# A change to a kernel

A Trainium2 kernel in Tile for eight cores. Each change is traced through the code before it is run; then its result is given, and at the end why.

## The inputs

From the reference program:

~~~python
D_MODEL = 1024
BATCH = 1
SEQ = 512
DEPTH = 2
HEAD_DIM = 64
SC_WIDTH = 512
SC_TAPS = 3
DA_HEADS = 8
DA_WIDTH = DA_HEADS * HEAD_DIM
DA_PAIRS = ((128, 1), (512, 4), (2048, 16))
CC_WIDTH = 512
CC_TAPS = 31
SB_HEADS = 8
SB_WIDTH = SB_HEADS * HEAD_DIM
BLOCK_Q = 128
D_FF = 2816
FFN_TAPS = 3
REL_BUCKETS = 32
REL_MAX_DIST = 2048
EPS = 1e-6
N_EVEN = (DEPTH + 1) // 2
N_ODD = DEPTH // 2
EVEN_IN = 3 * SC_WIDTH + 3 * DA_WIDTH
EVEN_MIX = SC_WIDTH + DA_WIDTH
ODD_IN = 2 * CC_WIDTH + 3 * SB_WIDTH
ODD_MIX = CC_WIDTH + SB_WIDTH
kernel_name = "hybrid_shortconv_dilated_conformer_stickbreak"
_drawn_inputs = setup_float32
def setup_float32(seed: int = 0) -> dict:
    key = jax.random.key(0)
    ks = jax.random.split(key, 20)
    nrm = lambda k, shape, scale: jax.random.normal(k, shape, jnp.float32) * scale
    return {
        "x": nrm(ks[0], (BATCH, SEQ, D_MODEL), 1.0),
        "norm_g": 1.0 + nrm(ks[1], (DEPTH, 4, D_MODEL), 0.05),
        "rel_bias": nrm(ks[2], (REL_BUCKETS, DA_HEADS), 0.5),
        "w_in_even": nrm(ks[3], (N_EVEN, D_MODEL, EVEN_IN), D_MODEL ** -0.5),
        "w_out_even": nrm(ks[4], (N_EVEN, EVEN_MIX, D_MODEL), EVEN_MIX ** -0.5),
        "w_sc": nrm(ks[5], (N_EVEN, SC_TAPS, SC_WIDTH), SC_TAPS ** -0.5),
        "w_in_odd": nrm(ks[6], (N_ODD, D_MODEL, ODD_IN), D_MODEL ** -0.5),
        "w_out_odd": nrm(ks[7], (N_ODD, ODD_MIX, D_MODEL), ODD_MIX ** -0.5),
        "w_cc": nrm(ks[8], (N_ODD, CC_TAPS, CC_WIDTH), CC_TAPS ** -0.5),
        "b_cc": nrm(ks[9], (N_ODD, CC_WIDTH), 0.02),
        "ln_cc_g": 1.0 + nrm(ks[10], (N_ODD, CC_WIDTH), 0.05),
        "ln_cc_b": nrm(ks[11], (N_ODD, CC_WIDTH), 0.02),
        "w_up": nrm(ks[12], (DEPTH, D_MODEL, 2 * D_FF), D_MODEL ** -0.5),
        "w_ffn_conv": nrm(ks[13], (DEPTH, FFN_TAPS, D_FF), FFN_TAPS ** -0.5),
        "b_ffn_conv": nrm(ks[14], (DEPTH, D_FF), 0.02),
        "w_down": nrm(ks[15], (DEPTH, D_FF, D_MODEL), D_FF ** -0.5),
    }
def setup_float32(seed=0):
    import zlib
    import numpy as np
    out = dict(_drawn_inputs(seed))
    spreads = {}
    factors = {'b_cc': 3.66, 'ln_cc_b': 7.483, 'b_ffn_conv': 3.616}
    for name, (base, spread) in spreads.items():
        noise = np.random.default_rng([zlib.crc32(name.encode()), seed]).standard_normal(out[name].shape)
        drawn = base * np.exp(spread * noise) if base else spread * noise
        out[name] = __import__('jax').numpy.asarray(drawn.astype(out[name].dtype))
    for name, factor in factors.items():
        out[name] = (out[name] * factor).astype(out[name].dtype)
    return out
def setup_inputs():
    return {k: jnp.asarray(v).astype(jnp.bfloat16) for k, v in setup_float32(0).items()}
~~~

## The kernel

This version passes the check below.

~~~python
import math
import ml_dtypes
import numpy as np
import concourse.bass as bass
import concourse.tile as tile
from concourse import masks, mybir
BF = mybir.dt.bfloat16
F32 = mybir.dt.float32
ACT = mybir.ActivationFunctionType
ALU = mybir.AluOpType
AX = mybir.AxisListType
GROUPS = [list(range(8))]
P = 128
S = 512
RW = 64
EPS = 1e-6
NEG = -1e30
WT = (128, 128, 96)
def input_shard_spec():
    ax = ("core_a", "core_b", "hbm")
    return {
        "rel_bias": (None, ax),
        "w_sc": (None, None, ax),
        "w_cc": (None, None, ax),
        "b_cc": (None, ax),
        "w_ffn_conv": (None, None, ax),
        "b_ffn_conv": (None, ax),
    }
def _bias_table():
    d = 511 - np.arange(640)
    dd = np.maximum(d, 1).astype(np.float32)
    large = 16 + (np.log(dd / np.float32(16)) / np.float32(math.log(128)) * np.float32(16)).astype(np.int32)
    large = np.minimum(large, 31)
    b = np.where(d < 16, d, large)
    cnt = (d <= 128).astype(int) + (d % 4 == 0) + (d % 16 == 0)
    ok = (d >= 0) & (cnt > 0)
    t = np.zeros((34, 640), np.float32)
    for x in range(640):
        if ok[x]:
            t[b[x], x] = 1.0
            hi = np.float32(ml_dtypes.bfloat16(math.log(cnt[x])))
            t[32, x] = hi
            t[33, x] = math.log(cnt[x]) - hi
        else:
            t[32, x] = NEG
    return t.astype(ml_dtypes.bfloat16)
def kernel(tc: tile.TileContext, ins: dict, outs: list) -> None:
    nc = tc.nc
    V, A, G, T, SY = nc.vector, nc.scalar, nc.gpsimd, nc.tensor, nc.sync
    x_in = ins["x"][0]
    out = outs[0][0]
    pid = SY.partition_id()
    def gate(dma, after):
        tc.add_manual_dep(
            dma.ins,
            after.ins.name,
            mybir.DependencyInfo(mybir.DependencyClass.Sync, mybir.DependencyReason.DATA),
            reason="gate",
        )
    with tc.manual_schedule(), tc.sbuf_pool(name="cst", bufs=1) as cst, tc.sbuf_pool(name="wk", bufs=1) as wk, tc.sbuf_pool(
        name="wbig", bufs=4
    ) as wbig, tc.psum_pool(name="acc", bufs=6) as acc, tc.psum_pool(name="aux", bufs=2) as aux:
        def ps(pool, shape=(P, S), dt=F32):
            return pool.tile(list(shape), dt, tag="b", name="psb")
        early_cm = tc.sbuf_pool(name="early", bufs=1)
        early = early_cm.__enter__()
        xt = []
        for i in range(4):
            t = early.tile([P, 1024], BF, name=f"x{i}")
            SY.dma_start(out=t[:], in_=x_in[i * P : (i + 1) * P, :])
            xt.append(t)
        rb34 = early.tile([34, 1], BF, name="rb34")
        V.memset(rb34[:], 1.0)
        zer = cst.tile([P, S], BF, name="zer")
        V.memset(zer[:], 0.0)
        epst = cst.tile([P, 1], F32, name="epst")
        V.memset(epst[:], EPS)
        scr = cst.tile([P, 1], F32, name="scr")
        gsc = cst.tile([1, 1], BF, name="gsc")
        avg = cst.tile([RW, RW], BF, name="avg")
        V.memset(avg[:], 1.0 / 512)
        rowsB = early.tile([P, P], BF, name="rowsB")
        V.memset(rowsB[:], 0.0)
        G.dma_start(out=rb34[0:32, :], in_=ins["rel_bias"][:, :])
        oh = early.tile([34, 640], BF, name="oh")
        tab = nc.inline_tensor(_bias_table(), name="biastab")
        G.dma_start(out=oh[:], in_=tab[:])
        rowsA = early.tile([8, P], BF, name="rowsA")
        G.dma_start(out=rowsA[:], in_=ins["norm_g"][0, 0].rearrange("(n p) -> n p", p=P))
        def preload(f):
            A.activation(scr[:], epst[:], f)
        preload(ACT.Sqrt)
        wie = early.tile([P, 8, 3, 2, RW], BF, name="wie")
        wsrc = ins["w_in_even"][0].rearrange("(k p) (h m r c) -> p k h m r c", p=P, h=2, m=3, r=8)
        for m in (1, 0, 2):
            for h in (1, 0):
                SY.dma_start(out=wie[:, :, m, h, :], in_=wsrc[:, :, h, m, bass.ds(pid, 1), :].rearrange("p k r c -> p k (r c)"))
        ident = cst.tile([P, P], BF, name="ident")
        masks.make_identity(nc, ident[:])
        flip = cst.tile([P, P], BF, name="flip")
        G.memset(flip[:], 0.0)
        G.affine_select(out=flip[:], in_=flip[:], compare_op=ALU.not_equal, fill=1.0, base=-127, pattern=[[1, P]], channel_multiplier=1)
        wf = ins["w_ffn_conv"]
        bf_ = ins["b_ffn_conv"]
        wcc = ins["w_cc"][0]
        rowl = [
            (rowsB[24:27, 0:64], ins["w_sc"][0]),
            (rowsB[0:6, :], wf[:, :, 0:128].rearrange("l t c -> (l t) c")),
            (rowsB[6:12, :], wf[:, :, 128:256].rearrange("l t c -> (l t) c")),
            (rowsB[12:18, 0:96], wf[:, :, 256:352].rearrange("l t c -> (l t) c")),
            (rowsB[27:42, :].rearrange("i (b c) -> i b c", b=2), wcc[0:30, :].rearrange("(i b) c -> i b c", b=2)),
            (rowsB[42:43, 0:64], wcc[30:31, :]),
        ]
        for t in range(3):
            rowl.append((rowsB[18 + 2 * t : 20 + 2 * t, 0 : WT[t]], bf_[:, t * 128 : t * 128 + WT[t]]))
        for h in range(2):
            rowl.append((rowsB[43:44, h * 64 : h * 64 + 64], ins["b_cc"][:, :]))
        rowl.append((rowsB[44:52, 0:64], ins["ln_cc_g"][0].rearrange("(r c) -> r c", c=64)))
        rowl.append((rowsB[52:60, 0:64], ins["ln_cc_b"][0].rearrange("(r c) -> r c", c=64)))
        for o_, i_ in rowl[:6]:
            G.dma_start(out=o_, in_=i_)
        def warm(tl, n):
            for _ in range(n):
                T.matmul(tl[:, 0:S], lhsT=zer[:, 0:P], rhs=zer[:], start=True, stop=True, skip_group_check=True)
        wz = ps(aux)
        warm(wz, 9)
        gc0 = early.tile([P, 8], BF, name="gc0")
        bp = ps(aux, (P, 5))
        bh = early.tile([P, 10], BF, name="bh")
        bvh = early.tile([10, P], BF, name="bvh")
        bdr = nc.dram_tensor("bias_rows", [2, 640], BF, kind="Internal")
        def bias_mm():
            for c in range(5):
                T.matmul(bp[:, c : c + 1], lhsT=oh[:, c * P : c * P + P], rhs=rb34[:], start=True, stop=True)
        def bias_row():
            V.tensor_copy(bh[:, 0:5], bp[:])
            V.tensor_sub(bh[:, 5:10], bp[:], bh[:, 0:5])
            pt = ps(aux, (P, 2, P), BF)
            T.transpose(pt[0:10, 0], bh[:], ident[:])
            T.transpose(pt[:, 1, 0:8], rowsA[:], ident[0:8, 0:8])
            V.tensor_copy(bvh[:], pt[0:10, 0])
            V.tensor_copy(gc0[:], pt[:, 1, 0:8])
            SY.dma_start(out=bdr.rearrange("h (c p) -> (h c) p", p=P), in_=bvh[:])
        hT = early.tile([P, 8, S], BF, name="hT")
        ss = early.tile([P, 4], F32, name="xss")
        sd = early.tile([P, 4], F32, name="xsd")
        rs = early.tile([P, 4], F32, name="xrs")
        xns, pts = {}, {}
        def square(i):
            if i == 1:
                sq = early.tile([P, 1024], BF, name="xn", bufs=2)
                V.scalar_tensor_tensor(out=sq[:], in0=xt[i][:], scalar=1.0, in1=xt[i][:], op0=ALU.mult, op1=ALU.mult, accum_out=ss[:, i : i + 1])
            else:
                sq = early.tile([P, 1024], BF, name="xsq")
                A.activation(sq[:], xt[i][:], ACT.Square, accum_out=ss[:, i : i + 1])
        def root(i):
            A.activation(sd[:, i : i + 1], ss[:, i : i + 1], ACT.Sqrt, bias=epst[:], scale=1.0 / 1024)
        def xnorm(i):
            V.reciprocal(rs[:, i : i + 1], sd[:, i : i + 1])
            xns[i] = early.tile([P, 1024], BF, name="xn", bufs=2)
            V.tensor_scalar(out=xns[i][:], in0=xt[i][:], scalar1=rs[:, i : i + 1], scalar2=None, op0=ALU.mult)
        def xtrans(i):
            pts[i] = ps(acc, (P, 8, P), BF)
            for k in range(8):
                T.transpose(pts[i][:, k], xns[i][:, k * P : (k + 1) * P], ident[:])
        def fold(m, eng, k0=0, k1=8):
            w = wie[:, k0:k1, m].rearrange("p k h c -> p k (h c)")
            eng.tensor_tensor(w, w, gc0[:, k0:k1].unsqueeze(2).to_broadcast([P, k1 - k0, P]), op=ALU.mult)
        square(0)
        root(0)
        square(1)
        bias_mm()
        square(2)
        root(1)
        root(2)
        square(3)
        root(3)
        xnorm(0)
        xtrans(0)
        warm(wz, 2)
        xnorm(1)
        bias_row()
        xtrans(1)
        warm(wz, 2)
        xnorm(2)
        xtrans(2)
        warm(wz, 2)
        V.tensor_copy(hT[:, :, 0:P], pts[0][:])
        xnorm(3)
        xtrans(3)
        warm(wz, 1)
        V.tensor_copy(hT[:, :, P : 2 * P], pts[1][:])
        A.activation(hT[:, :, 2 * P : 3 * P], pts[2][:], ACT.Copy)
        fold(1, V, 0, 4)
        fold(1, G, 4, 8)
        V.tensor_copy(hT[:, 0:4, 3 * P :], pts[3][:, 0:4])
        A.activation(hT[:, 4:8, 3 * P :], pts[3][:, 4:8], ACT.Copy)
        preload(ACT.Exp)
        fold(0, V)
        for o_, i_ in rowl[6:]:
            G.dma_start(out=o_, in_=i_)
        fold(2, G)
        xo_b = early.tile([P, S], BF, name="xo_b")
        for h in range(2):
            SY.dma_start(out=xo_b[h * 64 : h * 64 + 64, :], in_=x_in[bass.ds(pid * RW, RW), h * 512 : h * 512 + 512])
        MK = cst.tile([P, S], BF, name="MK")
        G.memset(MK[:], 0.0)
        G.affine_select(out=MK[:], in_=MK[:], compare_op=ALU.is_gt, fill=1.0, base=384, pattern=[[-1, S]], channel_multiplier=1)
        xT = cst.tile([P, S], F32, name="xT")
        G.tensor_copy(xT[:], xo_b[:])
        def load_wout(w):
            t = wbig.tile([P, 8, 1024], BF, tag="big", name="wout")
            src = w.rearrange("(h r p) n -> h p r n", h=2, p=64)
            return t, [
                (lambda h=h, q=q: SY.dma_start(out=t[h * 64 : h * 64 + 64, q * 4 : q * 4 + 4], in_=src[h, :, q * 4 : q * 4 + 4]))
                for q in range(2)
                for h in range(2)
            ]
        def load_up(l):
            t = cst.tile([P, 8, 704], BF, name=f"wup{l}")
            src = ins["w_up"][l].rearrange("(k p) n -> p k n", p=P)
            return t, [
                (
                    lambda h=h, q=q: SY.dma_start(
                        out=t[:, q * 4 : q * 4 + 4, h * 352 : h * 352 + 352],
                        in_=src[:, q * 4 : q * 4 + 4, bass.ds(pid * 352 + h * 2816, 352)],
                    )
                )
                for q in range(2)
                for h in range(2)
            ]
        def load_down(l):
            src = ins["w_down"][l].rearrange("(r c) n -> c r n", c=352)
            ts, fs = [], []
            for t in range(3):
                w = wbig.tile([P, 8, 1024], BF, tag="big", name="wdn")
                for q in range(4):
                    fs.append(
                        lambda w=w, t=t, q=q: SY.dma_start(
                            out=w[0 : WT[t], q * 2 : q * 2 + 2], in_=src[t * 128 : t * 128 + WT[t], q * 2 : q * 2 + 2]
                        )
                    )
                ts.append(w)
            return ts, fs
        def issue(fs, after=None):
            for i, f in enumerate(fs):
                d = f()
                if after is not None:
                    gate(d, after)
        def tick(ap):
            return G.tensor_copy(gsc[:], ap)
        wout0, fs = load_wout(ins["w_out_even"][0])
        issue(fs[0:1])
        Wt = cst.tile([P, 2, S], BF, name="Wt")
        for h in range(2):
            SY.dma_start(out=Wt[:, h], in_=bass.AP(tensor=bdr, offset=h * 640, ap=[[1, P], [1, S]]))
        issue(fs[1:])
        gbc = cst.tile([P, 7, S], BF, name="gbc")
        for h in range(2):
            SY.dma_start(
                out=gbc[h * 64 : h * 64 + 64],
                in_=bass.AP(tensor=ins["norm_g"], offset=1024 + h * 512, ap=[[0, 64], [1024, 7], [1, S]]),
            )
        wup = [None, None]
        wup[0], fs = load_up(0)
        issue(fs)
        recv = {}
        def rtile(name, shape):
            recv[name] = cst.tile(shape, BF, name="r_" + name)
        rtile("ev", [P, 8, RW])
        for l in range(2):
            for t in range(3):
                rtile(f"f{l}{t}", [P, 8, RW])
        for b in range(3):
            for q in range(2):
                rtile(f"h{b}{q}", [P, 8, 4, RW])
        rtile("cc", [RW, 8, RW])
        ydr = cst.tile([P, 8, RW], BF, name="r_yd")
        recv["yd"] = ydr
        def rap(n):
            return recv[n][64:128] if n == "yd" else (recv[n][0:96] if n[0] == "f" and n[-1] == "2" else recv[n][:])
        with tc.collective(replica_groups=GROUPS, shared_outs=[rap(n) for n in recv], sems=len(recv)) as cc:
            semof = {n: cc.sems[i] for i, n in enumerate(recv)}
            def a2a(n, src):
                inc = cc.remote_dma_broadcast_einops(rap(n), src, remote_sem=semof[n], rearrange="R p S f -> S p R f")
                cc.wait_inc(semof[n], inc, acquire=[rap(n)])
            def gather(n, src, pat):
                inc = cc.remote_dma_broadcast_einops(rap(n), src, remote_sem=semof[n], repeat=pat)
                cc.wait_inc(semof[n], inc, acquire=[rap(n)])
            def bcn(ap, n=8):
                return ap.unsqueeze(1).to_broadcast([ap.shape[0], n, RW])
            QO = (3, 2, 1, 0)
            pT = [ps(acc) for _ in range(3)]
            sps = {}
            def inproj(m):
                for k in range(8):
                    T.matmul(pT[m][:], lhsT=wie[:, k, m].rearrange("p h c -> p (h c)"), rhs=hT[:, k, :], start=k == 0, stop=k == 7, skip_group_check=True)
            qT = wk.tile([P, S], BF, name="qT")
            kT = wk.tile([P, S], BF, name="kT")
            vT = wk.tile([P, S], BF, name="vT")
            def biasmm(a):
                N = (a + 1) * P
                sps[a] = ps(acc)
                for h in range(2):
                    T.matmul(sps[a][:, :N], lhsT=flip[:], rhs=Wt[:, h, P * (3 - a) :], start=h == 0, stop=False, skip_group_check=True)
            def qk(a, start):
                N = (a + 1) * P
                T.matmul(sps[a][:, :N], lhsT=qT[64:128, a * P : (a + 1) * P], rhs=kT[64:128, :N], start=start, stop=True, skip_group_check=True)
            inproj(1)
            inproj(0)
            V.tensor_copy(kT[64:128], pT[1][64:128])
            gc = wk.tile([RW, S], F32, name="gc", tag="f", bufs=4)
            A.activation(gc[:], pT[1][0:64], ACT.Copy)
            A.activation(qT[64:128], pT[0][64:128], ACT.Copy, scale=0.125)
            gb = wk.tile([RW, S], F32, name="gb", tag="f", bufs=4)
            A.activation(gb[:], pT[0][0:64], ACT.Copy)
            for a in (3, 2, 1):
                biasmm(a)
            colB = cst.tile([P, 64], F32, name="colB")
            pt = ps(aux, (P, P), BF)
            T.transpose(pt[:], rowsB[:], ident[:])
            V.tensor_copy(colB[:], pt[:, 0:64])
            dsc = cst.tile([RW, 3, RW], BF, name="dsc")
            for t in range(3):
                V.tensor_scalar(out=dsc[:, t], in0=ident[0:64, 0:64], scalar1=colB[0:64, 24 + t : 25 + t], scalar2=None, op0=ALU.mult)
            for a in (3, 2, 1):
                qk(a, False)
            biasmm(0)
            qk(0, False)
            inproj(2)
            early_cm.__exit__(None, None, None)
            ysE = wk.tile([P, 8, RW], BF, name="ysE")
            den = wk.tile([P, 4], F32, name="den")
            nmx = wk.tile([P, 4], F32, name="nmx")
            rdn = wk.tile([P, 4], F32, name="rdn")
            prs = {}
            up = wk.tile([RW, 2 + S], BF, name="up")
            for a in QO:
                N = (a + 1) * P
                V.reduce_max(nmx[:, a : a + 1], sps[a][:, :N], axis=AX.X, negate=True)
                prs[a] = wk.tile([P, S], BF, name="pr", bufs=4)
                A.activation(prs[a][:, :N], sps[a][:, :N], ACT.Exp, bias=nmx[:, a : a + 1], accum_out=den[:, a : a + 1])
            A.activation(vT[64:128], pT[2][64:128], ACT.Copy)
            V.memset(up[:, 0:2], 0.0)
            vr = wk.tile([P, 4, RW], BF, name="vr")
            pv = ps(aux, (P, 4, RW), BF)
            oT = ps(aux)
            def pnorm(a):
                N = (a + 1) * P
                V.reciprocal(rdn[:, a : a + 1], den[:, a : a + 1])
                V.tensor_scalar(out=prs[a][:, :N], in0=prs[a][:, :N], scalar1=rdn[:, a : a + 1], scalar2=None, op0=ALU.mult)
            pps, pts = {}, {}
            def ptrans(a, pr):
                pps[a] = ps(acc, (P, 4, P), BF)
                for b in range(a + 1):
                    T.transpose(pps[a][:, b], pr[:, b * P : (b + 1) * P], ident[:])
            def pevac(a, eng):
                pts[a] = wk.tile([P, 4, P], BF, name="pTs", bufs=4)
                if eng is A:
                    A.activation(pts[a][:, : a + 1], pps[a][:, : a + 1], ACT.Copy)
                else:
                    V.tensor_copy(pts[a][:, : a + 1], pps[a][:, : a + 1])
            def pv_mm(a, oT, vr):
                for b in range(a + 1):
                    T.matmul(oT[64:128, a * P : a * P + P], lhsT=vr[:, b], rhs=pts[a][:, b], start=b == 0, stop=b == a, skip_group_check=True)
            pnorm(3)
            pnorm(2)
            pnorm(1)
            pnorm(0)
            V.tensor_tensor(up[:, 2:], pT[2][0:64], gc[:], op=ALU.mult)
            ptrans(3, prs[3])
            ptrans(2, prs[2])
            for b in range(4):
                T.transpose(pv[:, b], vT[64:128, b * P : (b + 1) * P], ident[64:128, 64:128])
            pevac(3, A)
            V.tensor_copy(vr[:], pv[:])
            ptrans(1, prs[1])
            ptrans(0, prs[0])
            pevac(2, V)
            pevac(1, A)
            pevac(0, V)
            cps = ps(acc)
            for t in range(3):
                T.matmul(cps[0:64, :], lhsT=dsc[:, t], rhs=up[:, t : t + S], start=t == 0, stop=t == 2)
            V.tensor_tensor(ysE[0:64].rearrange("p s f -> p (s f)"), cps[0:64, :], gb[:], op=ALU.mult)
            for a in QO:
                pv_mm(a, oT, vr)
            A.activation(ysE[64:128].rearrange("p s f -> p (s f)"), oT[64:128, :], ACT.Copy)
            a2a("ev", ysE[:])
            preload(ACT.Sqrt)
            pair = cst.tile([P, P], F32, name="pair")
            for a in range(2):
                for b in range(2):
                    G.tensor_copy(pair[a * 64 : a * 64 + 64, b * 64 : b * 64 + 64], ident[a * 64 : a * 64 + 64, a * 64 : a * 64 + 64])
            ge = tick(recv["ev"][0:1, 7, 0:1])
            dff = cst.tile([P, 6, P], BF, name="dff")
            G.tensor_tensor(dff[:], ident[:].unsqueeze(1).to_broadcast([P, 6, P]), colB[:, 12:18].unsqueeze(2).to_broadcast([P, 6, P]), op=ALU.mult)
            late_cm = tc.sbuf_pool(name="late", bufs=1, reuse_waits="tile")
            late = late_cm.__enter__()
            wdn = [None, None]
            wdn[0], fd = load_down(0)
            issue(fd[0:4], ge)
            mixE = ps(aux)
            warm(mixE, 6)
            def rowproj(items, mix=None):
                if mix is None:
                    mix = ps(aux)
                n_k = len(items)
                for i, (l, w) in enumerate(items):
                    for h in range(2):
                        T.matmul(mix[h * 64 : h * 64 + 64, :], lhsT=l, rhs=w[:, h * 512 : h * 512 + 512], start=i == 0, stop=i == n_k - 1, skip_group_check=True)
                return mix
            def rstd(ssv, n):
                sp = ps(aux, (P, 1))
                for i in range(n):
                    T.matmul(sp[:], lhsT=pair[:], rhs=ssv[:, i : i + 1], start=i == 0, stop=i == n - 1)
                sdv = wk.tile([P, 1], F32, name="sd", bufs=4)
                A.activation(sdv[:], sp[:], ACT.Sqrt, bias=epst[:], scale=1.0 / 1024)
                rsv = wk.tile([P, 1], F32, name="rs", bufs=4)
                V.reciprocal(rsv[:], sdv[:])
                return rsv
            def norm_res(mix, j, b, nxt_act):
                wz = ps(acc)
                if b is not None:
                    warm(wz, 2)
                sq = wk.tile([P, S], BF, name="nsq", bufs=2)
                ssv = wk.tile([P, 2], F32, name="ssv", bufs=4)
                A.activation(sq[:], mix[:], ACT.Square, accum_out=ssv[:, 0:1])
                tg = wk.tile([P, S], F32, name="tg", tag="f", bufs=4)
                V.tensor_tensor(tg[:], mix[:], gbc[:, j - 1], op=ALU.mult)
                rsv = rstd(ssv, 1)
                if b is None:
                    xf = []
                    for h in range(2):
                        c = slice(h * 256, h * 256 + 256)
                        xf.append(late.tile([P, 256], BF, name=f"xf{h}"))
                        V.scalar_tensor_tensor(out=xf[h][:], in0=tg[:, c], scalar=rsv[:], in1=xT[:, c], op0=ALU.mult, op1=ALU.add)
                    return xf
                warm(wz, 5)
                ss2 = wk.tile([P, 2], F32, name="ssv", bufs=4)
                for h in range(2):
                    c = slice(h * 256, h * 256 + 256)
                    V.scalar_tensor_tensor(out=xT[:, c], in0=tg[:, c], scalar=rsv[:], in1=xT[:, c], op0=ALU.mult, op1=ALU.add)
                    A.activation(sq[:, c], xT[:, c], ACT.Square, accum_out=ss2[:, h : h + 1])
                xg = wk.tile([P, S], F32, name="xg", tag="f", bufs=4)
                V.tensor_tensor(xg[:], xT[:], gbc[:, j], op=ALU.mult)
                rs2 = rstd(ss2, 2)
                warm(wz, 3)
                hh = wk.tile([P, S], BF, name="hh", bufs=2)
                hs = wk.tile([P, 2, 4, RW], BF, name="hs", bufs=2)
                pth = []
                for q in range(2):
                    c = slice(q * 256, q * 256 + 256)
                    V.tensor_scalar(out=hh[:, c], in0=xg[:, c], scalar1=rs2[:], scalar2=None, op0=ALU.mult)
                    pt = ps(acc, (P, 2, P), BF)
                    pth.append(pt)
                    for j2 in range(2):
                        T.transpose(pt[:, j2], hh[:, q * 256 + j2 * P : q * 256 + j2 * P + P], ident[:])
                    dst = hs[:, q].rearrange("p a f -> p (a f)")
                    if q == 0:
                        V.tensor_copy(dst, pt[:].rearrange("p a f -> p (a f)"))
                    else:
                        A.activation(dst, pt[:].rearrange("p a f -> p (a f)"), ACT.Copy)
                    gather(f"h{b}{q}", hs[:, q], "R p k f -> S p R k f")
                preload(nxt_act)
                warm(wz, 6)
                return tick(recv[f"h{b}1"][0:1, 7, 3, 0:1])
            def hrhs(b, k):
                h, j = k // 4, k % 4
                return recv[f"h{b}{j // 2}"][:, :, (j % 2) * 2 + h, :]
            KP = ((0, 4, 1, 5), (2, 6, 3, 7))
            mix = rowproj([(recv["ev"][:, r], wout0[:, r]) for r in range(8)], mixE)
            gh = norm_res(mix, 1, 0, ACT.Silu)
            issue(fd[4:], gh)
            dcc = cst.tile([P, 16, RW], BF, name="dcc")
            for h in range(2):
                sl = slice(h * 64, h * 64 + 64)
                G.tensor_tensor(dcc[sl], ident[sl, sl].unsqueeze(1).to_broadcast([64, 16, RW]), colB[sl, 27:43].unsqueeze(2).to_broadcast([64, 16, RW]), op=ALU.mult)
            def ffn(l, b):
                w = wup[l]
                tl = {}
                for g in range(2):
                    for t in range(3):
                        tl[t, g] = ps(acc)
                def mm(t, g, ks):
                    c0 = g * 352 + t * 128
                    for k in ks:
                        m_ = T.matmul(tl[t, g][0 : WT[t], :], lhsT=w[:, k, c0 : c0 + WT[t]], rhs=hrhs(b, k), start=k == 0, stop=k == 7, skip_group_check=True)
                    return m_
                for g in range(2):
                    for t in range(3):
                        mm(t, g, KP[0])
                cps = []
                for t in range(3):
                    mm(t, 0, KP[1])
                    wdt = WT[t]
                    g_ = tl[t, 0]
                    if t < 2:
                        cv = wk.tile([P, S], F32, name="cv", bufs=2)
                        def tap(i):
                            return colB[:, t * 6 + l * 3 + i : t * 6 + l * 3 + i + 1]
                        V.tensor_scalar(out=cv[:], in0=g_[:], scalar1=tap(2), scalar2=None, op0=ALU.mult)
                        V.scalar_tensor_tensor(out=cv[:, 1:], in0=g_[:, : S - 1], scalar=tap(1), in1=cv[:, 1:], op0=ALU.mult, op1=ALU.add)
                        V.scalar_tensor_tensor(out=cv[:, 2:], in0=g_[:, : S - 2], scalar=tap(0), in1=cv[:, 2:], op0=ALU.mult, op1=ALU.add)
                        cps.append(cv)
                    else:
                        gp = wk.tile([P, 2 + S], BF, name="gp", bufs=1)
                        V.memset(gp[:, 0:2], 0.0)
                        A.activation(gp[0:wdt, 2:], g_[0:wdt, :], ACT.Copy)
                def silu(t, cp):
                    wdt = WT[t]
                    sl = wk.tile([P, S], F32, name="sl", tag="f", bufs=4)
                    A.activation(sl[0:wdt], cp[0:wdt, :], ACT.Silu, bias=colB[0:wdt, 18 + 2 * t + l : 19 + 2 * t + l])
                    return sl
                def conv(t):
                    wdt = WT[t]
                    cp = ps(acc)
                    for tap in range(3):
                        T.matmul(cp[0:wdt, :], lhsT=dff[0:wdt, l * 3 + tap, 0:wdt], rhs=gp[0:wdt, tap : tap + S], start=tap == 0, stop=tap == 2)
                    return cp
                def fin_t(t, sl):
                    wdt = WT[t]
                    at = wk.tile([P, 8, RW], BF, name="at", bufs=3)
                    V.tensor_tensor(at[0:wdt].rearrange("p s f -> p (s f)"), tl[t, 1][0:wdt, :], sl[0:wdt], op=ALU.mult)
                    a2a(f"f{l}{t}", at[0:wdt])
                mm(0, 1, KP[1])
                fin_t(0, silu(0, cps[0]))
                mm(1, 1, KP[1])
                cp2 = conv(2)
                sl2 = silu(2, cp2)
                fin_t(1, silu(1, cps[1]))
                mm(2, 1, KP[1])
                preload(ACT.Sqrt)
                fin_t(2, sl2)
                wd = wdn[l]
                mix = rowproj([(recv[f"f{l}{t}"][0 : WT[t], r], wd[t][0 : WT[t], r]) for t in range(3) for r in range(8)])
                return mix, tick(recv[f"f{l}2"][0:1, 7, 0:1])
            mix, gf = ffn(0, 0)
            wio = late.tile([P, 8, 5, RW], BF, name="wio")
            wsrc = ins["w_in_odd"][0].rearrange("(k p) (j r c) -> p k j r c", p=P, j=5, r=8)
            fi = []
            for j, pos in ((0, 0), (1, 1), (2, 2), (3, 3), (4, 4)):
                fi.append(lambda j=j, pos=pos: SY.dma_start(out=wio[:, :, pos], in_=wsrc[:, :, j, bass.ds(pid, 1), :].rearrange("p k r c -> p k (r c)")))
            wout1, fw = load_wout(ins["w_out_odd"][0])
            wup[1], fu = load_up(1)
            wdn[1], fd = load_down(1)
            issue(fi + fw[0:2], gf)
            gh = norm_res(mix, 3, 1, ACT.Sigmoid)
            issue(fw[2:] + fu, gh)
            pO = [ps(acc) for _ in range(2)]
            pV = ps(acc)
            for ks in KP:
                for m in range(2):
                    for k in ks:
                        T.matmul(pO[m][:], lhsT=wio[:, k, 2 * m : 2 * m + 2].rearrange("p h c -> p (h c)"), rhs=hrhs(1, k), start=k == 0, stop=k == 7, skip_group_check=True)
                for k in ks:
                    for h in range(2):
                        T.matmul(pV[h * 64 : h * 64 + 64, 0:256], lhsT=wio[:, k, 4], rhs=hrhs(1, k)[:, h * 4 : h * 4 + 4], start=k == 0, stop=k == 7, skip_group_check=True)
            sg = late.tile([RW, S], F32, name="sg", bufs=1)
            A.activation(sg[:], pO[0][64:128], ACT.Sigmoid)
            G2 = late.tile([P, S + 30], BF, name="G2")
            V.memset(G2[0:64, 0:30], 0.0)
            V.memset(G2[64:128, 0:29], 0.0)
            V.memset(G2[64:128, 541:542], 0.0)
            V.tensor_tensor(G2[0:64, 30:542], pO[0][0:64], sg[:], op=ALU.mult)
            V.tensor_copy(G2[64:128, 29:541], G2[0:64, 30:542])
            A.activation(qT[64:128], pO[1][0:64], ACT.Copy, scale=0.125)
            A.activation(kT[64:128], pO[1][64:128], ACT.Copy)
            ysC = late.tile([RW, 8, RW], BF, name="ysC")
            ysD = late.tile([P, 8, RW], BF, name="ysD")
            sps = {}
            for a in QO:
                sps[a] = ps(acc)
            cps = ps(acc)
            def conv_cc(i0, i1):
                for i in range(i0, i1):
                    for h in range(2):
                        T.matmul(cps[h * 64 : h * 64 + 64, 0:256], lhsT=dcc[:, i], rhs=G2[:, 2 * i + h * 256 : 2 * i + h * 256 + 256], start=i == 0, stop=i == 15, skip_group_check=True)
            conv_cc(0, 7)
            qk(3, True)
            qk(2, True)
            conv_cc(7, 16)
            qk(1, True)
            qk(0, True)
            rr, Cs, prs = {}, {}, {}
            def sig(a):
                N = (a + 1) * P
                rr[a] = late.tile([P, S], F32, name="r", bufs=4)
                A.activation(rr[a][:, :N], sps[a][:, :N], ACT.Sigmoid, scale=-1.0)
            def scan(a):
                N = (a + 1) * P
                Cs[a] = C = late.tile([P, S + 1], F32, name="C", bufs=4)
                V.memset(C[:, N : N + 1], 1.0)
                u0 = P * (3 - a)
                rev = slice(u0 + N - 1, u0 - 1 if u0 else None, -1)
                V.tensor_tensor_scan(out=C[:, N - 1 :: -1], data0=rr[a][:, N - 1 :: -1], data1=MK[:, rev], initial=1.0, op0=ALU.mult, op1=ALU.max)
            def diff(a, eng):
                N = (a + 1) * P
                prs[a] = wk.tile([P, S], BF, name="pr", bufs=4)
                eng.tensor_tensor(prs[a][:, :N], Cs[a][:, 1 : N + 1], Cs[a][:, 0:N], op=ALU.subtract)
            sig(3)
            sig(2)
            scan(3)
            diff(3, V)
            for h in range(2):
                A.activation(ysC[:, h * 4 : h * 4 + 4].rearrange("p s f -> p (s f)"), cps[h * 64 : h * 64 + 64, 0:256], ACT.Identity, bias=colB[h * 64 : h * 64 + 64, 43:44])
            a2a("cc", ysC[:])
            sig(1)
            sig(0)
            vT1 = late.tile([P, 256], BF, name="vT1")
            A.activation(vT1[:], pV[:, 0:256], ACT.Copy)
            pv = ps(aux, (P, 2, P), BF)
            for b in range(2):
                T.transpose(pv[:, b], vT1[:, b * P : (b + 1) * P], ident[:])
            vr1 = late.tile([P, 4, RW], BF, name="vr1")
            A.activation(vr1[:].rearrange("p (h b) c -> p b h c", h=2), pv[:].rearrange("p b (h c) -> p b h c", h=2), ACT.Copy)
            oT = ps(aux)
            scan(2)
            diff(2, V)
            scan(1)
            diff(1, V)
            ptrans(3, prs[3])
            pevac(3, A)
            ptrans(2, prs[2])
            pevac(2, A)
            preload(ACT.Sqrt)
            ptrans(1, prs[1])
            scan(0)
            diff(0, V)
            yc = recv["cc"]
            mp = ps(acc, (P, RW))
            for r_ in range(8):
                gcc = T.matmul(mp[0:64, :], lhsT=avg[:], rhs=yc[:, r_], start=r_ == 0, stop=r_ == 7)
            issue(fd[0:1], gcc)
            ptrans(0, prs[0])
            pv_mm(3, oT, vr1)
            pv_mm(2, oT, vr1)
            pevac(1, A)
            A.activation(ysD[64:128, 4:8].rearrange("p s f -> p (s f)"), oT[64:128, 256:512], ACT.Copy)
            dd = late.tile([RW, 8, RW], F32, name="dd", bufs=1)
            dsq = late.tile([RW, 8, RW], BF, name="dsq")
            vp = ps(acc, (P, RW))
            pv_mm(1, oT, vr1)
            for h in range(2):
                c = slice(h * 4, h * 4 + 4)
                V.tensor_tensor(dd[:, c], yc[:, c], bcn(mp[0:64, :], 4), op=ALU.subtract)
                A.activation(dsq[:, c], dd[:, c], ACT.Square)
                for r_ in range(h * 4, h * 4 + 4):
                    T.matmul(vp[0:64, :], lhsT=avg[:], rhs=dsq[:, r_], start=r_ == 0, stop=r_ == 7)
            pevac(0, V)
            pv_mm(0, oT, vr1)
            lsd = late.tile([RW, RW], F32, name="lsd")
            A.activation(lsd[:], vp[0:64, :], ACT.Sqrt, bias=epst[0:64])
            preload(ACT.Silu)
            def bcc(c0, h):
                return colB[0:64, c0 + h * 4 : c0 + h * 4 + 4].unsqueeze(2).to_broadcast([RW, 4, RW])
            HS = (slice(0, 4), slice(4, 8))
            V.tensor_copy(ysD[64:128, 0:4].rearrange("p s f -> p (s f)"), oT[64:128, 0:256])
            a2a("yd", ysD[64:128])
            for h in range(2):
                V.tensor_tensor(dd[:, HS[h]], dd[:, HS[h]], bcc(44, h), op=ALU.mult)
            mixO = ps(aux)
            warm(mixO, 5)
            lrs = late.tile([RW, RW], F32, name="lrs")
            V.reciprocal(lrs[:], lsd[:])
            gyd = tick(ydr[64:65, 7, 0:1])
            issue(fd[1:5], gyd)
            for h in range(2):
                V.tensor_tensor(dd[:, HS[h]], dd[:, HS[h]], bcn(lrs[:], 4), op=ALU.mult)
            for h in range(2):
                V.tensor_tensor(dd[:, HS[h]], dd[:, HS[h]], bcc(52, h), op=ALU.add)
                A.activation(ydr[0:64, HS[h]], dd[:, HS[h]], ACT.Silu)
            preload(ACT.Sqrt)
            mix = rowproj([(ydr[:, r], wout1[:, r]) for r in range(8)], mixO)
            gh = norm_res(mix, 5, 2, ACT.Silu)
            issue(fd[5:], gh)
            mix, _ = ffn(1, 2)
            xf = norm_res(mix, 7, None, None)
        fin = wbig.tile([P, 2, 8, 512], BF, tag="big", name="fin")
        with tc.collective(replica_groups=GROUPS, shared_outs=[fin[:, h, :, 0:256] for h in range(2)], sems=2) as c2:
            for h in range(2):
                inc = c2.remote_dma_broadcast_einops(fin[:, h, :, 0:256], xf[h][:], remote_sem=c2.sems[h], repeat="R p f -> S p R f")
                c2.wait_inc(c2.sems[h], inc, acquire=[fin[:, h, :, 0:256]])
        for h in range(2):
            for q in range(2):
                c0 = q * 512 + h * 256
                SY.dma_start(
                    out=out.rearrange("(r p) n -> p r n", p=64)[:, :, c0 : c0 + 256],
                    in_=fin[q * 64 : q * 64 + 64, h, :, 0:256],
                )
        late_cm.__exit__(None, None, None)
~~~

## The check

Each version is built for the chip and then run in the instruction-level simulator with its race detector on. The run must end, and the outputs must be finite and agree with the reference within bounds. A version can fail by a data race, a semaphore race, a deadlock, NaN or inf, wrong values, a read of memory that it has not written, or a refusal by the build. The simulator fills memory that was never written with NaN and refuses most reads of bytes that still belong to an earlier tile. Tile gives a tile its slot at its first write; tiles of one tag take their slots in the order in which the code first writes them, while other ready work may be reordered; a deadlock over slots is found when the kernel is built.

## Change 1, to the kernel above

~~~diff
--- before.py
+++ after.py
@@ -132,14 +132,16 @@
         def bias_mm():
             for c in range(5):
                 T.matmul(bp[:, c : c + 1], lhsT=oh[:, c * P : c * P + P], rhs=rb34[:], start=True, stop=True)
+        def gain_col():
+            pt = ps(aux, (P, 8), BF)
+            T.transpose(pt[:], rowsA[:], ident[0:8, 0:8])
+            V.tensor_copy(gc0[:], pt[:])
         def bias_row():
             V.tensor_copy(bh[:, 0:5], bp[:])
             V.tensor_sub(bh[:, 5:10], bp[:], bh[:, 0:5])
-            pt = ps(aux, (P, 2, P), BF)
+            pt = ps(aux, (P, 1, P), BF)
             T.transpose(pt[0:10, 0], bh[:], ident[:])
-            T.transpose(pt[:, 1, 0:8], rowsA[:], ident[0:8, 0:8])
             V.tensor_copy(bvh[:], pt[0:10, 0])
-            V.tensor_copy(gc0[:], pt[:, 1, 0:8])
             SY.dma_start(out=bdr.rearrange("h (c p) -> (h c) p", p=P), in_=bvh[:])
         hT = early.tile([P, 8, S], BF, name="hT")
         ss = early.tile([P, 4], F32, name="xss")
@@ -148,7 +150,7 @@
         xns, pts = {}, {}
         def square(i):
             if i == 1:
-                sq = early.tile([P, 1024], BF, name="xn", bufs=2)
+                sq = early.tile([P, 1024], BF, name="xn", bufs=3)
                 V.scalar_tensor_tensor(out=sq[:], in0=xt[i][:], scalar=1.0, in1=xt[i][:], op0=ALU.mult, op1=ALU.mult, accum_out=ss[:, i : i + 1])
             else:
                 sq = early.tile([P, 1024], BF, name="xsq")
@@ -157,7 +159,7 @@
             A.activation(sd[:, i : i + 1], ss[:, i : i + 1], ACT.Sqrt, bias=epst[:], scale=1.0 / 1024)
         def xnorm(i):
             V.reciprocal(rs[:, i : i + 1], sd[:, i : i + 1])
-            xns[i] = early.tile([P, 1024], BF, name="xn", bufs=2)
+            xns[i] = early.tile([P, 1024], BF, name="xn", bufs=3)
             V.tensor_scalar(out=xns[i][:], in0=xt[i][:], scalar1=rs[:, i : i + 1], scalar2=None, op0=ALU.mult)
         def xtrans(i):
             pts[i] = ps(acc, (P, 8, P), BF)
@@ -178,23 +180,22 @@
         xnorm(0)
         xtrans(0)
         warm(wz, 2)
+        gain_col()
         xnorm(1)
+        xtrans(1)
+        warm(wz, 1)
+        xnorm(2)
+        V.tensor_copy(hT[:, :, 0:P], pts[0][:])
+        A.activation(hT[:, :, P : 2 * P], pts[1][:], ACT.Copy)
+        xtrans(2)
+        warm(wz, 1)
+        xnorm(3)
         bias_row()
-        xtrans(1)
+        xtrans(3)
         warm(wz, 2)
-        xnorm(2)
-        xtrans(2)
-        warm(wz, 2)
-        V.tensor_copy(hT[:, :, 0:P], pts[0][:])
-        xnorm(3)
-        xtrans(3)
-        warm(wz, 1)
-        V.tensor_copy(hT[:, :, P : 2 * P], pts[1][:])
+        fold(1, G)
         A.activation(hT[:, :, 2 * P : 3 * P], pts[2][:], ACT.Copy)
-        fold(1, V, 0, 4)
-        fold(1, G, 4, 8)
-        V.tensor_copy(hT[:, 0:4, 3 * P :], pts[3][:, 0:4])
-        A.activation(hT[:, 4:8, 3 * P :], pts[3][:, 4:8], ACT.Copy)
+        V.tensor_copy(hT[:, :, 3 * P :], pts[3][:])
         preload(ACT.Exp)
         fold(0, V)
         for o_, i_ in rowl[6:]:
@@ -364,10 +365,10 @@
                 for b in range(a + 1):
                     T.matmul(oT[64:128, a * P : a * P + P], lhsT=vr[:, b], rhs=pts[a][:, b], start=b == 0, stop=b == a, skip_group_check=True)
             pnorm(3)
+            V.tensor_tensor(up[:, 2:], pT[2][0:64], gc[:], op=ALU.mult)
             pnorm(2)
             pnorm(1)
             pnorm(0)
-            V.tensor_tensor(up[:, 2:], pT[2][0:64], gc[:], op=ALU.mult)
             ptrans(3, prs[3])
             ptrans(2, prs[2])
             for b in range(4):
@@ -380,10 +381,11 @@
             pevac(1, A)
             pevac(0, V)
             cps = ps(acc)
+            pv_mm(3, oT, vr)
             for t in range(3):
                 T.matmul(cps[0:64, :], lhsT=dsc[:, t], rhs=up[:, t : t + S], start=t == 0, stop=t == 2)
             V.tensor_tensor(ysE[0:64].rearrange("p s f -> p (s f)"), cps[0:64, :], gb[:], op=ALU.mult)
-            for a in QO:
+            for a in (2, 1, 0):
                 pv_mm(a, oT, vr)
             A.activation(ysE[64:128].rearrange("p s f -> p (s f)"), oT[64:128, :], ACT.Copy)
             a2a("ev", ysE[:])
@@ -490,23 +492,24 @@
                 for g in range(2):
                     for t in range(3):
                         mm(t, g, KP[0])
-                cps = []
+                cvs = []
+                def tap(t, i):
+                    return colB[:, t * 6 + l * 3 + i : t * 6 + l * 3 + i + 1]
+                def taps(t):
+                    g_, cv = tl[t, 0], cvs[t]
+                    V.scalar_tensor_tensor(out=cv[:, 1:], in0=g_[:, : S - 1], scalar=tap(t, 1), in1=cv[:, 1:], op0=ALU.mult, op1=ALU.add)
+                    V.scalar_tensor_tensor(out=cv[:, 2:], in0=g_[:, : S - 2], scalar=tap(t, 0), in1=cv[:, 2:], op0=ALU.mult, op1=ALU.add)
                 for t in range(3):
                     mm(t, 0, KP[1])
-                    wdt = WT[t]
                     g_ = tl[t, 0]
                     if t < 2:
                         cv = wk.tile([P, S], F32, name="cv", bufs=2)
-                        def tap(i):
-                            return colB[:, t * 6 + l * 3 + i : t * 6 + l * 3 + i + 1]
-                        V.tensor_scalar(out=cv[:], in0=g_[:], scalar1=tap(2), scalar2=None, op0=ALU.mult)
-                        V.scalar_tensor_tensor(out=cv[:, 1:], in0=g_[:, : S - 1], scalar=tap(1), in1=cv[:, 1:], op0=ALU.mult, op1=ALU.add)
-                        V.scalar_tensor_tensor(out=cv[:, 2:], in0=g_[:, : S - 2], scalar=tap(0), in1=cv[:, 2:], op0=ALU.mult, op1=ALU.add)
-                        cps.append(cv)
+                        A.activation(cv[:], g_[:], ACT.Copy, scale=tap(t, 2))
+                        cvs.append(cv)
                     else:
                         gp = wk.tile([P, 2 + S], BF, name="gp", bufs=1)
                         V.memset(gp[:, 0:2], 0.0)
-                        A.activation(gp[0:wdt, 2:], g_[0:wdt, :], ACT.Copy)
+                        A.activation(gp[0 : WT[2], 2:], g_[0 : WT[2], :], ACT.Copy)
                 def silu(t, cp):
                     wdt = WT[t]
                     sl = wk.tile([P, S], F32, name="sl", tag="f", bufs=4)
@@ -514,7 +517,7 @@
                     return sl
                 def conv(t):
                     wdt = WT[t]
-                    cp = ps(acc)
+                    cp = ps(aux)
                     for tap in range(3):
                         T.matmul(cp[0:wdt, :], lhsT=dff[0:wdt, l * 3 + tap, 0:wdt], rhs=gp[0:wdt, tap : tap + S], start=tap == 0, stop=tap == 2)
                     return cp
@@ -524,11 +527,15 @@
                     V.tensor_tensor(at[0:wdt].rearrange("p s f -> p (s f)"), tl[t, 1][0:wdt, :], sl[0:wdt], op=ALU.mult)
                     a2a(f"f{l}{t}", at[0:wdt])
                 mm(0, 1, KP[1])
-                fin_t(0, silu(0, cps[0]))
+                taps(0)
+                sl0 = silu(0, cvs[0])
+                taps(1)
+                fin_t(0, sl0)
                 mm(1, 1, KP[1])
                 cp2 = conv(2)
+                sl1 = silu(1, cvs[1])
                 sl2 = silu(2, cp2)
-                fin_t(1, silu(1, cps[1]))
+                fin_t(1, sl1)
                 mm(2, 1, KP[1])
                 preload(ACT.Sqrt)
                 fin_t(2, sl2)
@@ -546,7 +553,7 @@
             wdn[1], fd = load_down(1)
             issue(fi + fw[0:2], gf)
             gh = norm_res(mix, 3, 1, ACT.Sigmoid)
-            issue(fw[2:] + fu, gh)
+            issue(fw[2:] + fu[0:3], gh)
             pO = [ps(acc) for _ in range(2)]
             pV = ps(acc)
             for ks in KP:
@@ -582,6 +589,8 @@
             conv_cc(7, 16)
             qk(1, True)
             qk(0, True)
+            mixO = ps(aux)
+            warm(mixO, 2)
             rr, Cs, prs = {}, {}, {}
             def sig(a):
                 N = (a + 1) * P
@@ -615,56 +624,56 @@
             vr1 = late.tile([P, 4, RW], BF, name="vr1")
             A.activation(vr1[:].rearrange("p (h b) c -> p b h c", h=2), pv[:].rearrange("p b (h c) -> p b h c", h=2), ACT.Copy)
             oT = ps(aux)
+            preload(ACT.Sqrt)
             scan(2)
-            diff(2, V)
+            diff(2, G)
             scan(1)
-            diff(1, V)
+            diff(1, G)
+            scan(0)
+            diff(0, G)
             ptrans(3, prs[3])
-            pevac(3, A)
-            ptrans(2, prs[2])
-            pevac(2, A)
-            preload(ACT.Sqrt)
-            ptrans(1, prs[1])
-            scan(0)
-            diff(0, V)
+            pevac(3, V)
+            warm(mixO, 2)
             yc = recv["cc"]
             mp = ps(acc, (P, RW))
             for r_ in range(8):
                 gcc = T.matmul(mp[0:64, :], lhsT=avg[:], rhs=yc[:, r_], start=r_ == 0, stop=r_ == 7)
-            issue(fd[0:1], gcc)
-            ptrans(0, prs[0])
+            issue(fu[3:], gcc)
             pv_mm(3, oT, vr1)
-            pv_mm(2, oT, vr1)
-            pevac(1, A)
-            A.activation(ysD[64:128, 4:8].rearrange("p s f -> p (s f)"), oT[64:128, 256:512], ACT.Copy)
+            ptrans(2, prs[2])
             dd = late.tile([RW, 8, RW], F32, name="dd", bufs=1)
             dsq = late.tile([RW, 8, RW], BF, name="dsq")
             vp = ps(acc, (P, RW))
-            pv_mm(1, oT, vr1)
             for h in range(2):
                 c = slice(h * 4, h * 4 + 4)
                 V.tensor_tensor(dd[:, c], yc[:, c], bcn(mp[0:64, :], 4), op=ALU.subtract)
                 A.activation(dsq[:, c], dd[:, c], ACT.Square)
-                for r_ in range(h * 4, h * 4 + 4):
-                    T.matmul(vp[0:64, :], lhsT=avg[:], rhs=dsq[:, r_], start=r_ == 0, stop=r_ == 7)
+            pevac(2, V)
+            ptrans(1, prs[1])
+            ptrans(0, prs[0])
+            pevac(1, V)
             pevac(0, V)
+            for r_ in range(8):
+                T.matmul(vp[0:64, :], lhsT=avg[:], rhs=dsq[:, r_], start=r_ == 0, stop=r_ == 7)
+            pv_mm(2, oT, vr1)
+            A.activation(ysD[64:128, 4:8].rearrange("p s f -> p (s f)"), oT[64:128, 256:512], ACT.Copy)
+            pv_mm(1, oT, vr1)
             pv_mm(0, oT, vr1)
             lsd = late.tile([RW, RW], F32, name="lsd")
             A.activation(lsd[:], vp[0:64, :], ACT.Sqrt, bias=epst[0:64])
             preload(ACT.Silu)
+            V.tensor_copy(ysD[64:128, 0:4].rearrange("p s f -> p (s f)"), oT[64:128, 0:256])
+            a2a("yd", ysD[64:128])
             def bcc(c0, h):
                 return colB[0:64, c0 + h * 4 : c0 + h * 4 + 4].unsqueeze(2).to_broadcast([RW, 4, RW])
             HS = (slice(0, 4), slice(4, 8))
-            V.tensor_copy(ysD[64:128, 0:4].rearrange("p s f -> p (s f)"), oT[64:128, 0:256])
-            a2a("yd", ysD[64:128])
             for h in range(2):
                 V.tensor_tensor(dd[:, HS[h]], dd[:, HS[h]], bcc(44, h), op=ALU.mult)
-            mixO = ps(aux)
-            warm(mixO, 5)
+            warm(mixO, 6)
             lrs = late.tile([RW, RW], F32, name="lrs")
             V.reciprocal(lrs[:], lsd[:])
             gyd = tick(ydr[64:65, 7, 0:1])
-            issue(fd[1:5], gyd)
+            issue(fd[0:5], gyd)
             for h in range(2):
                 V.tensor_tensor(dd[:, HS[h]], dd[:, HS[h]], bcn(lrs[:], 4), op=ALU.mult)
             for h in range(2):
~~~

### Trace

1. Hunks in order.
 - `gain_col` takes a tile of its own from `aux` (tag "b", 2 slots), and `bias_row`'s `pt` loses its second half.
 - `xn` goes from 2 to 3 buffers.
 - The prologue is reordered: `gain_col()` before `xnorm(1)`, `bias_row()` after `xnorm(3)`; `fold(1)` runs wholly on G, and the hT copies move between V and A.
 - The `up` product and `pv_mm(3, ...)` move earlier.
 - In `ffn`, tap 2 becomes an ACT Copy with a column scale, `taps` is new, `conv` takes `aux`, and the silu order changes.
 - `fu` is split, its last DMA gated on `gcc`.
 - `mixO` is first written before the sigmoids.
 - Three `diff`s go to G, the odd evacuations go to V, and the `vp` sums and PV products move. `fd[0:5]` is gated on `gyd`.

2. `aux` in the prologue. Every tile comes from `pool.tile(list(shape), dt, tag="b", name="psb")`, and `aux` has `bufs=2`. First writes in code order: `wz` by `warm(wz, 9)`, `bp` by `bias_mm()`, then `gain_col`'s `pt`, then `bias_row`'s `pt`. The first two occupy both slots. Is either free when `T.transpose(pt[:], rowsA[:], ident[0:8, 0:8])` is reached?
 - `wz` is written again by `warm(wz, 1)` after `xtrans(1)` and after `xtrans(2)`, and by `warm(wz, 2)` after `xtrans(3)`. All are later on T than this transpose, so `wz` is not released.
 - `bp` is read only by `V.tensor_copy(bh[:, 0:5], bp[:])` and `V.tensor_sub(bh[:, 5:10], bp[:], bh[:, 0:5])`. Both are in `bias_row()`, now after `xnorm(3)`.

3. The cycle in code order. T's transpose needs `bp`'s or `wz`'s slot. `bp`'s needs the two V reads. On V, ahead of them, stand `V.tensor_copy(gc0[:], pt[:])`, which waits for that transpose, and `xnorm(1)` to `xnorm(3)`. `wz`'s needs T instructions behind the transpose. The Trainium skill gives VectorE a strict FIFO queue, and TensorE matmuls run in program order, so neither queue can step over its blocked head. `gain_col`'s transpose waits for V's `bh` copy, which is behind V's `gc0` copy, which waits for the transpose.

4. Could the builder lift the two `bp` reads ahead? They are ready once `bias_mm` and `rb34`/`oh` are done, so a free reordering would release `bp` and break the cycle. The body is under `with tc.manual_schedule()`, which indicates that the written order is kept on each engine; its implementation is not printed. In the earlier order, `bias_row` read `bp` before asking for its own `pt`, so two slots sufficed. Under the written order the cycle stands on every timing.

5. `xn` space. The additional buffer is 2048 bytes per partition.
 - `cst`: 75008, plus 96 for three small tiles padded to 32 bytes, so 75104.
 - `wk`: 36360, plus about 536 for small tiles and padding, so 36896.
 - `wbig`: 4 x 16384 = 65536.
 - `early`: x 8192, rowsB 256, oh 1280, rowsA 256, wie 6144, bvh 256, hT 8192, xn 6144, xsq 2048, xo_b 1024, smalls 192, so 33784.

 The sum is 211320 against about 208 KiB. It fits by 1672 bytes, if the builder keeps nothing else there. `late` is smaller, about 32.4 KB.

6. Prologue data. `gc0` is written by `gain_col` before `fold(1, G)`, and `fold(0, V)` and `fold(2, G)` follow. hT blocks 0 to 3 come from `pts[0]` to `pts[3]`, one full copy each. G reads `wie` and `gc0`, both SBUF. `bias_row` still writes `bvh` before the `bdr` DMA. These values are complete if the build gets that far.

7. Even mixer. `up[:, 2:]` reads `pT[2]` and `gc`, both earlier; `V.memset(up[:, 0:2], 0.0)` precedes. `pv_mm(3, oT, vr)` writes oT columns 384:512 and needs `pts[3]` and `vr`, both issued before. `(2, 1, 0)` covers columns 256, 128 and 0. Each group writes and closes its own columns, so a later `start` cannot spoil an open sum.

8. FFN. `A.activation(cv[:], g_[:], ACT.Copy, scale=tap(t, 2))` takes a [128,1] fp32 column of `colB`; the skill's ScalarE page allows a per-partition scale. `tap(t, i)` belongs to `ffn`, and `conv`'s loop variable `tap` hides it only inside `conv`. For t = 0, `taps(0)` adds shift 1 into `cv[:, 1:]` and shift 2 into `cv[:, 2:]`, before `silu(0, cvs[0])`; `taps(1)` precedes `silu(1, ...)`. `cv` has two buffers for two tiles. `cp` in `aux` finds the norm's tiles read already: `mix` by `tg`, `sp` by the square root. The sum is the same as before.

9. Odd mixer, `aux`. `mixO` holds one slot from its first warm matmuls. `pv` takes the other, and `oT` waits for `vr1`'s activation, which depends only on `pv`. `pv_mm(3)` comes later on T. Before `norm_res` asks for `sp`, oT's two evacuations are issued. Two slots suffice here.

10. Odd mixer, `acc`. First writes after the scores: pps3, mp, pps2, pps1, pps0, vp. Six slots, held by pV, cps and four sps, are freed by A's sigmoids, ysC and vT1 copies, none of which waits for those new tiles. `diff(2, G)` reads `Cs` and writes `prs`, all SBUF, legal for G. V's order scan 2, 1, 0, pevac(3), dd, pevac(2), pevac(1), pevac(0) matches T's order.

11. DMA gates. `fu[0:3]` and `fu[3:]` together are the four loads of `wup[1]`, and `fd[0:5]` and `fd[5:]` cover all twelve loads. `gcc` waits for "cc" alone, `gyd` for "yd" alone; neither needs a load gated behind it. `wout1` is still the first of the reused `big` tiles.

12. Weighing. Later regions close, and space fits narrowly. The first fault is in the prologue: three `aux` tiles live at once in two slots, with both releases queued behind the instruction that wants a slot. It should appear as a slot deadlock at build. The doubt is whether the builder would move the `bp` reads ahead despite the manual schedule. Forecast: deadlock.

Verdict before the run: it deadlocks (chance of passing: 24 in 100).

### Result

The version deadlocked.

~~~text
concourse.bass_interp.DeadlockException: Deadlock detected!
Tile psb_214 (needed by I-215, InstMatmult from kernel.py::137) is waiting for a slot of tag 'b' of pool 'aux' (bufs=2); all of that tag's slots are held by psb_165, psb_176.
If the tiles on a line above must be live at the same time, raise bufs= for their tag or give some of them another tag.
Core 0, ins I-216, InstTensorCopy from kernel.py::138 deadlocked waiting for instruction I-215, InstMatmult from kernel.py::137 to complete in instruction I-216
Core 0, ins I-217, InstReciprocal from kernel.py::161 deadlocked waiting for instruction I-216, InstTensorCopy from kernel.py::138 to start in instruction I-217
Core 0, ins I-219, InstTensorScalarPtr from kernel.py::163 deadlocked waiting for instruction I-217, InstReciprocal from kernel.py::161 to complete in instruction I-219
Core 0, ins I-221, InstMatmult from kernel.py::167 deadlocked waiting for instruction I-219, InstTensorScalarPtr from kernel.py::163 to complete in instruction I-221
Core 0, ins I-221, InstMatmult from kernel.py::167 deadlocked waiting for instruction I-215, InstMatmult from kernel.py::137 to start in instruction I-221
Core 0, ins I-222, InstMatmult from kernel.py::167 deadlocked waiting for instruction I-219, InstTensorScalarPtr from kernel.py::163 to complete in instruction I-222
Core 0, ins I-222, InstMatmult from kernel.py::167 deadlocked waiting for instruction I-221, InstMatmult from kernel.py::167 to start in instruction I-222
Core 0, ins I-223, InstMatmult from kernel.py::167 deadlocked waiting for instruction I-221, InstMatmult from kernel.py::167 to start in instruction I-223
Core 0, ins I-223, InstMatmult from kernel.py::167 deadlocked waiting for instruction I-222, Ins
~~~

## Trying a fix

Steps 2 and 3 found it: psb_214 is the pt of gain_col, I-215 its transpose, I-216 the gc0 copy; psb_165 and psb_176 are wz and bp. The message is cut after I-223. The repair must supply a slot outside aux; acc has one spare here.

~~~diff
--- before.py
+++ after.py
@@ -134,5 +134,5 @@
                 T.matmul(bp[:, c : c + 1], lhsT=oh[:, c * P : c * P + P], rhs=rb34[:], start=True, stop=True)
         def gain_col():
-            pt = ps(aux, (P, 8), BF)
+            pt = ps(acc, (P, 8), BF)
             T.transpose(pt[:], rowsA[:], ident[0:8, 0:8])
             V.tensor_copy(gc0[:], pt[:])
~~~

In acc the gain tile joins the four xtrans tiles: five of six slots, freed by the gc0 copy. The bias_row tile takes bp's slot after both reads, as before. Later acc and aux orders close on recount. The risk is a hidden fault: SBUF is nearly full, since early recounts to 33984 and the total to 211520 of about 212,800, and the Copy with a column scale has not run. The rest looks sound. Chance of passing: 84 in 100.

The patched version passed the check.

The patched version passed, so the cycle is gone and no second fault showed in the simulator; it was not run on a chip. The patch cures the fault and adds no order: `gain_col` and the rest of the change stay, for one `acc` slot in the prologue. The try's "must supply a slot outside aux" is too strong: moving the two `bp` reads ahead of `gain_col()` would also free an `aux` slot, though no run tested that. Its "one spare" is the count with the gain tile in place; beside the four `xtrans` tiles alone, `acc` has two free slots. The pass confirms the build and values, not each hunk alone.

## Why change 1 failed

The rule, from the check's text and the message, is that a tile takes its slot at its first write and waits while all slots of its tag are held. Before the change the lines were protected by their order: `bias_row()` read `bp` for the last time and only then wrote its own `pt`, which also carried the gain transpose, so two slots sufficed.

On a chip. The build stops while the instructions are being ordered, so no program exists and nothing reaches a chip.

The trace in hindsight. Steps 2 and 3 decided it: they name the two holders of the `aux` slots, and both releases lying behind the blocked transpose.

One sum in step 5 is false: "so 33784". Without the 192 of smalls the listed parts sum to 33792, and with them to 33984. So the "211320" is 211520, and "It fits by 1672 bytes" is about 1,300 against about 212,800. The fit still holds, and `late` stays smaller.

Step 4 left open, with the implementation of `manual_schedule` not printed, whether the builder could lift the reads of `bp`. The result settles that here: I-217 waits for I-216 to start, so V kept its written order. The forecast in step 12 stands, and the patched version's pass agrees with steps 6 to 11 on the later regions.

To carry over. When a change under a manual schedule adds a tile to a full tag or moves the last reads of a tile that holds one of its slots, list the holders at the new tile's first write and check that all uses of at least one holder can finish without waiting for that write, directly or behind another instruction in an engine's queue.
